# A change to a kernel

A Trainium2 kernel in Tile. Each change is traced through the code before it is run; then its result is given, and at the end why.

## The inputs

From the reference program:

~~~python
D_MODEL = 1024
BATCH = 1
SEQ = 1024
DEPTH = 1
CHUNK = 64
D_SHORT = D_MODEL
D_CONF = D_MODEL
SHORT_K = 3
CONF_K = 31
D_FF = -(-8 * D_MODEL // (3 * 256)) * 256
N_MOD = 6
EPS = 1e-6
LN_EPS = 1e-5
SPLITS = (D_SHORT, 2 * D_SHORT, 3 * D_SHORT,
          3 * D_SHORT + D_CONF, 3 * D_SHORT + 2 * D_CONF,
          3 * D_SHORT + 2 * D_CONF + D_MODEL)
D_IN = 3 * D_SHORT + 2 * D_CONF + 2 * D_MODEL
kernel_name = 'hybrid_shortconv_conformer_gated_block'
_drawn_inputs = setup_inputs
def setup_inputs(seed: int = 0) -> dict:
    key = jax.random.key(seed)
    ks = jax.random.split(key, 20)
    n = jax.random.normal
    d = D_MODEL
    return {
        'x': n(ks[0], (BATCH, SEQ, d), jnp.float32),
        'c': n(ks[1], (BATCH, d), jnp.float32),
        'w_ada': n(ks[2], (DEPTH, d, N_MOD * d), jnp.float32) * (0.5 * d ** -0.5),
        'b_ada': n(ks[3], (DEPTH, N_MOD * d), jnp.float32) * 0.02,
        'norm_mix_g': 1.0 + 0.05 * n(ks[4], (DEPTH, d), jnp.float32),
        'w_in': n(ks[5], (DEPTH, d, D_IN), jnp.float32) * d ** -0.5,
        'conv_short_w': n(ks[6], (DEPTH, SHORT_K, D_SHORT), jnp.float32) * SHORT_K ** -0.5,
        'w_short_out': n(ks[7], (DEPTH, D_SHORT, d), jnp.float32) * D_SHORT ** -0.5,
        'conv_conf_w': n(ks[8], (DEPTH, CONF_K, D_CONF), jnp.float32) * CONF_K ** -0.5,
        'conv_conf_b': n(ks[9], (DEPTH, D_CONF), jnp.float32) * 0.02,
        'conf_ln_g': 1.0 + 0.05 * n(ks[10], (DEPTH, D_CONF), jnp.float32),
        'conf_ln_b': n(ks[11], (DEPTH, D_CONF), jnp.float32) * 0.02,
        'w_conf_out': n(ks[12], (DEPTH, D_CONF, d), jnp.float32) * D_CONF ** -0.5,
        'w_o': n(ks[13], (DEPTH, d, d), jnp.float32) * d ** -0.5,
        'norm_ffn_g': 1.0 + 0.05 * n(ks[14], (DEPTH, d), jnp.float32),
        'w_ffn_in': n(ks[15], (DEPTH, d, 2 * D_FF), jnp.float32) * d ** -0.5,
        'w_ffn_out': n(ks[16], (DEPTH, D_FF, d), jnp.float32) * D_FF ** -0.5,
        'final_norm_g': 1.0 + 0.05 * n(ks[17], (d,), jnp.float32),
    }
def setup_inputs(seed=0):
    import zlib
    import numpy as np
    out = dict(_drawn_inputs(seed))
    spreads = {}
    factors = {'norm_mix_g': 3.012,
     'conv_conf_b': 25.169,
     'conf_ln_g': 46.514,
     'conf_ln_b': 64.0,
     'norm_ffn_g': 4.231}
    for name, (base, spread) in spreads.items():
        noise = np.random.default_rng([zlib.crc32(name.encode()), seed]).standard_normal(out[name].shape)
        drawn = base * np.exp(spread * noise) if base else spread * noise
        out[name] = __import__('jax').numpy.asarray(drawn.astype(out[name].dtype))
    for name, factor in factors.items():
        out[name] = (out[name] * factor).astype(out[name].dtype)
    return out
~~~

## The kernel

This version passes the check below.

~~~python
from contextlib import ExitStack
import numpy as np
import concourse.bass as bass
import concourse.tile as tile
from concourse import mybir
from concourse._compat import with_exitstack
F32 = mybir.dt.float32
F32R = mybir.dt.float32r
AF = mybir.ActivationFunctionType
ALU = mybir.AluOpType
P = 128
D = 1024
T = 1024
H = 512
KC = D // P
DFF = 2816
FC = DFF // P
SK = 3
CK = 31
EPS = 1e-6
LN_EPS = 1e-5
V_GMIX, V_GFFN, V_GFIN, V_LNG, V_LNB, V_CB = (8 * i for i in range(6))
V_SW = 48
V_CW = V_SW + SK * KC
V_ADA = V_CW + CK * KC
NV = V_ADA + 48
ADA_ORDER = [b for k in range(KC) for b in (8 + k, k)] + list(range(16, 48))
LEAD = 7
X1_AT = 2
AHEAD = 2
PAIRS = [
    ("p", 0), ("g", ("b", 2), ("b", 3)), ("p", 1), ("u", 3), ("q", 0), ("g", ("b", 4), ("b", 5)), ("p", 2), ("u", 4),
    ("p", 3), ("g", ("b", 6), ("b", 7)), ("q", 2), ("u", 5), ("p", 4), ("g", ("a", 0), ("a", 1)), ("p", 5), ("u", 6),
    ("q", 4), ("p", 6), ("p", 7), ("u", 7), ("q", 6), ("g", ("a", 2), ("a", 3)),
    ("g", ("a", 4), ("a", 5)), ("g", ("a", 6), ("a", 7)),
]
CONV_READS = 66
NORM_AT = 2
LAG = 2
POOL_LAST = (0, 3, 5)
PRODUCTS = "1265734"
GROUP, GROUPS = 3, 3
REST = 2 * GROUP * GROUPS
PIECES = [(0, 512), (512, 256), (768, 256)]
FILL = 264
@with_exitstack
def block_kernel(ctx: ExitStack, tc: tile.TileContext, xT, c, vecs, ada, w_first, w_plain, w_duals,
                 w_short, w_conf, w_o, w_fi, w_fo, w_last, outT):
    nc = tc.nc
    def pool(name, bufs, **kw):
        return ctx.enter_context(tc.tile_pool(name=name, bufs=bufs, **kw))
    def open_pool(name, bufs, stack=None, **kw):
        p = tc.tile_pool(name=name, bufs=bufs, reuse_waits="tile", **kw)
        return p, (stack.enter_context(p) if stack else p.__enter__())
    def close(*pools):
        for p, _ in reversed(pools):
            p.__exit__(None, None, None)
    cp = pool("const", 1)
    fill = pool("fill", 1)
    tp = pool("t", 58)
    rawp = pool("raw", 3)
    whp = pool("wh", 3)
    wlp = pool("wl", 3)
    psp = pool("ps", 6, space=bass.MemoryType.PSUM)
    ps2p = pool("ps2", 2, space=bass.MemoryType.PSUM)
    dram = pool("scratch", 1, space=bass.MemoryType.DRAM)
    gsp = pool("gs", 6)
    phase_1 = [open_pool("uc", 8), open_pool("diff", 1)]
    ucp, diffp = (p for _, p in phase_1)
    rawbp = pool("raw_b", 2, side="right")
    def ps_tile(name):
        return psp.tile([P, H], F32, tag="ps", name=name)
    def ps2_tile(name):
        return ps2p.tile([P, H], F32, tag="ps2", name=name)
    def hl_tile(name, dt=F32R):
        return tp.tile([P, H], dt, tag="t", name=name)
    def s_tile(name, dt=F32):
        return hl_tile(name, dt)
    def g_tile(name):
        return gsp.tile([P, H], F32, tag="gs", name=name)
    def f32(t):
        return t.bitcast(F32)
    halves = (slice(0, H), slice(H, T))
    nc.gpsimd.memset(fill.tile([P, FILL], F32, name="fill"), 0.0)
    vec = cp.tile([P, NV], F32, name="vec")
    cs = cp.tile([P, D], F32, name="cs")
    ones = cp.tile([P, P], F32, name="ones")
    nc.vector.memset(ones, 1.0)
    eps1 = cp.tile([P, 1], F32, name="eps1")
    nc.vector.memset(eps1, EPS)
    eps2 = cp.tile([P, 1], F32, name="eps2")
    nc.vector.memset(eps2, LN_EPS)
    mod = cp.tile([P, 48], F32, name="mod")
    aff1 = cp.tile([P, KC], F32, name="aff1")
    aff2 = cp.tile([P, KC], F32, name="aff2")
    wsum = cp.tile([P, CK // 2 * KC], F32, name="wsum")
    def col(base, k):
        return vec[:, base + k : base + k + 1]
    def modc(i):
        return mod[:, i : i + 1]
    raws = [rawp] * 3 + [rawbp] * 2
    def raw_tile(n=1024):
        raws.append(raws.pop(0))
        return raws[-1].tile([P, 1024], F32, tag="raw", name="raw")[:, :n]
    def load(src, n=1024):
        raw = raw_tile(n)
        nc.sync.dma_start(raw, src)
        return raw
    def weights(src, n=1024, after=(), lo_engine=nc.vector):
        return split_w(load(src, n), n, after, lo_engine)
    def split_w(raw, n, after=(), lo_engine=nc.vector):
        wh = whp.tile([P, 1024], F32R, tag="wh", name="wh")[:, :n]
        wl = wlp.tile([P, 1024], F32R, tag="wl", name="wl")[:, :n]
        with ExitStack() as order:
            for ins in after:
                order.enter_context(tc.issue_after(ins))
            nc.scalar.copy(wh, raw)
            lo_engine.tensor_tensor(wl, raw, f32(wh), ALU.subtract)
        return wh, wl
    def dual_units(mats, n, early=False, eng=nc.vector):
        a = {}
        def get(*blocks):
            for b in blocks:
                a[b] = load(mats[("11", "12", "21", "22").index(b)], n)
        def unit(m):
            if early:
                get(*{"1": ("11",), "2": ("12",), "6": ("21", "22", "11"), "3": ("12",), "4": ("22",)}.get(m, ()))
            elif m == "1":
                get("11", "12", "21", "22")
            if m in "12":
                return split_w(a["1" + m], n, (), eng)
            if m == "6":
                a["s1"] = a["22"] if early else raw_tile(n)
                eng.tensor_tensor(a["s1"], a["21"], a["22"], ALU.add)
                eng.tensor_tensor(a["21"], a["21"], a["11"], ALU.add)
                eng.tensor_tensor(a["11"], a["11"], a["s1"], ALU.add)
            elif m == "3":
                eng.tensor_tensor(a["12"], a["12"], a["11"], ALU.add)
            return split_w(a[{"6": "11", "5": "s1", "7": "21", "3": "12", "4": "22"}[m]], n, (), eng)
        return {m: (lambda m=m: unit(m)) for m in PRODUCTS}
    plan = [(w_first[k], LEAD * P) for k in range(KC)]
    plan += [(w_plain[0], 1024)]
    for d in range(len(PAIRS) // 2):
        units = dual_units([w_duals[d, m] for m in range(4)], 1024, eng=nc.gpsimd)
        plan += [units[m] for m in PRODUCTS]
    plan += [(w_short[k], 1024, (), nc.gpsimd) for k in range(KC)]
    plan += [(w[k], 1024) for w in (w_conf, w_o) for _ in range(2) for k in range(KC)]
    ready = []
    def next_w(ahead=AHEAD):
        fetch(ahead + 1)
        return ready.pop(0)
    def fetch(n):
        while plan and len(ready) < n:
            unit = plan.pop(0)
            ready.append(unit() if callable(unit) else weights(*unit))
    def modulation(i, raw=None):
        b = ADA_ORDER[i]
        if raw is None:
            raw = load(ada[i])
        else:
            nc.sync.dma_start(raw, ada[i])
        nc.vector.tensor_tensor_reduce(
            out=raw, in0=raw, in1=cs, scale=1.0, scalar=col(V_ADA, b),
            op0=ALU.mult, op1=ALU.add, accum_out=modc(b),
        )
    def affine(dst, k, sc, g):
        nc.vector.scalar_tensor_tensor(
            out=dst[:, k : k + 1], in0=modc(sc + k), scalar=1.0, in1=col(g, k),
            op0=ALU.add, op1=ALU.mult,
        )
    def mm3(outs, wsl, w, xs, first, last, again=False):
        wh, wl = w[0][:, wsl], w[1][:, wsl]
        for ps, (xh, xl) in zip(outs, xs):
            nc.tensor.matmul(ps, wh, xh, start=first, stop=False, skip_group_check=again)
            nc.tensor.matmul(ps, wh, xl, start=False, stop=False, skip_group_check=again)
        for ps, (xh, _) in zip(outs, xs):
            mm3.ins = nc.tensor.matmul(ps, wl, xh, start=False, stop=last, skip_group_check=again).ins
    def col_block(w, act, hs, name):
        outs = [ps_tile(f"{name}{h}") for h in hs]
        for k in range(KC):
            mm3(outs, slice(k * P, k * P + P), w, [act[k][h] for h in hs], k == 0, k == KC - 1)
        return outs
    def product(banks, m, t, evac=None, between=None, y_tile=ps2_tile):
        w = next_w()
        b = {"1": "x", "6": "x", "7": "x", "4": "x", "2": "y", "5": "z", "3": "z"}[m]
        n = len(t)
        for p in range(2):
            if m in "125":
                banks[b, p] = (y_tile if b == "y" else ps_tile)(b)
            ps = banks[b, p]
            for k in range(n):
                c0 = (p * n + k) * P
                mm3([ps], slice(c0, c0 + P), w, [t[k]], m in "125" and k == 0, k == n - 1, m in "6734")
            if evac:
                evac(p, m, ps)
            if between and p == 0:
                between()
    def split(src, tile_of, name):
        hi, lo = tile_of(name + "h", dt=F32R), tile_of(name + "l", dt=F32R)
        nc.scalar.copy(hi, src)
        split.ins = nc.vector.tensor_tensor(lo, src, f32(hi), ALU.subtract).ins
        return hi, lo
    def t_pair(name):
        return hl_tile(name + "h"), hl_tile(name + "l")
    def t_split(src, hi, lo):
        nc.scalar.copy(hi, src)
        nc.vector.tensor_tensor(lo, src, f32(hi), ALU.subtract)
    def minus(out, a, b):
        nc.vector.scalar_tensor_tensor(out=out, in0=a, scalar=-1.0, in1=b, op0=ALU.mult, op1=ALU.subtract)
    def rstd_start(ss, eps, name, n=H, tile_of=g_tile):
        r, t = tile_of(name + "r")[:, :n], tile_of(name + "t")[:, :n]
        ss = ss[:, :n]
        nc.scalar.activation(t, ss, AF.Ln, bias=eps)
        exp = nc.scalar.activation(r, t, AF.Exp, scale=-0.5)
        return ss, eps, r, t, exp.ins
    def rstd_end(ss, eps, r, t, exp):
        nc.vector.scalar_tensor_tensor(out=t, in0=r, scalar=-0.5, in1=r, op0=ALU.mult, op1=ALU.mult)
        nc.vector.scalar_tensor_tensor(out=t, in0=ss, scalar=eps, in1=t, op0=ALU.add, op1=ALU.mult)
        nc.vector.scalar_tensor_tensor(out=r, in0=t, scalar=1.5, in1=r, op0=ALU.add, op1=ALU.mult)
        return r
    def rstd(*args):
        return rstd_end(*rstd_start(*args))
    def load_ln(ins):
        with tc.issue_after(ins):
            nc.scalar.activation(cp.tile([P, 1], F32, name="ln"), ones[:, :1], AF.Ln)
    def modulate(src, r, scale, shift, name):
        begin = nc.vector.scalar_tensor_tensor(out=src, in0=src, scalar=scale, in1=r, op0=ALU.mult, op1=ALU.mult)
        hi, lo = hl_tile(name + "h"), hl_tile(name + "l")
        act = nc.scalar.activation(hi, src, AF.Identity, bias=shift)
        last = nc.vector.scalar_tensor_tensor(
            out=lo, in0=src, scalar=shift, in1=f32(hi), op0=ALU.add, op1=ALU.subtract
        )
        nc.scalar.activation(src, src, AF.Identity, bias=shift)
        modulate.ins = begin.ins, act.ins, last.ins
        return hi, lo
    def first_operands(act, n=2):
        return [(next_w(), act(k)) for k in range(n)]
    def row_blocks(act, n, name, ops=(), unit=lambda k: next_w()):
        outs = [(ps_tile if o < 6 else ps2_tile)(f"{name}{o}") for o in range(n)]
        ops = list(ops)
        for k in range(KC):
            if k == len(ops):
                xs = act(k)
                ops.append((unit(k), xs))
            if k == KC - 2:
                continue
            for o in range(n):
                for kk in range(KC - 2, KC) if k == KC - 1 else (k,):
                    w, xs = ops[kk]
                    mm3([outs[o]], slice(o * P, o * P + P), w, [xs], kk == 0, kk == KC - 1)
        return outs
    x = {}
    def squares_x(h):
        for k in range(KC):
            x[k, h] = s_tile(f"x{k}{h}")
            nc.sync.dma_start(x[k, h], xT[k, :, halves[h]])
            sq = g_tile("sq")
            nc.scalar.activation(sq, x[k, h], AF.Square, scale=1.0 / 32.0)
            if k == 0:
                acc = sq
            else:
                eng = nc.gpsimd if h else nc.vector
                eng.tensor_tensor(acc, acc, sq, ALU.add)
        return acc
    def norm_start(acc, name, n=H, tile_of=g_tile, ss_tile=ps_tile):
        ss = ss_tile("ss")
        nc.tensor.matmul(ss[:, :n], ones, acc, start=True, stop=True)
        return rstd_start(ss, eps1, name, n, tile_of)
    u = []
    gate_dram = {(b, j): dram.tile([P, T], F32, name=f"gate_{b}{j}") for b in "ab" for j in range(KC)}
    def uc_tile(name, n=T + CK - 1, dt=F32):
        return ucp.tile([P, T + CK - 1], dt, tag="uc", name=name)[:, :n]
    def u_tile(j):
        t = uc_tile(f"u{j}")
        nc.gpsimd.memset(t[:, : CK - 1], 0.0)
        return t
    def glu(j, h, gl, vc):
        if h == 0:
            u.append(u_tile(j))
        sig = g_tile("sig")
        nc.scalar.activation(sig, gl, AF.Sigmoid)
        nc.vector.tensor_tensor(u[j][:, CK - 1 + h * H : CK - 1 + (h + 1) * H], vc, sig, ALU.mult)
    def gate(b, j, h, ps):
        sig = g_tile("sig")
        nc.scalar.activation(sig, ps, AF.Sigmoid)
        nc.scalar.dma_start(gate_dram[b, j][:, halves[h]], sig)
    hT = [[None, None] for _ in range(KC)]
    rx_0 = rstd_end(*norm_start(squares_x(0), "rx0"))
    nc.sync.dma_start(cs, c.to_broadcast([P, D]))
    nc.sync.dma_start(vec, vecs)
    silu = nc.scalar.activation(cs, cs, AF.Silu)
    load_ln(silu.ins)
    def lead_w(k):
        return weights(w_first[k], LEAD * P, modulate.ins[:1], nc.gpsimd if k > X1_AT + 2 else nc.vector)
    def act_x(k, h):
        nonlocal rx_1
        if h == 0:
            with ExitStack() as after:
                if k:
                    after.enter_context(tc.issue_after(modulate.ins[0]))
                for i in range(2 * k, 2 * k + 2):
                    modulation(i, ucp.tile([P, T + CK - 1], F32, tag="uc", name="ada")[:, :D])
            affine(aff1, k, 8, V_GMIX)
        hT[k][h] = modulate(x[k, h], rx_1 if h else rx_0, aff1[:, k : k + 1], modc(k), f"h{k}{h}")
        if h == 0:
            if k == X1_AT:
                rx_1 = squares_x(1)
            elif k == X1_AT + 2:
                with tc.issue_after(mm3.ins), tc.issue_after(modulate.ins[1]):
                    rx_1 = norm_start(rx_1, "rx1", ss_tile=ps2_tile)
            elif k == X1_AT + 3:
                with tc.issue_after(modulate.ins[2]):
                    rx_1 = rstd_end(*rx_1)
        return hT[k][h]
    rx_1 = None
    for h in range(2):
        lead = row_blocks(lambda k: act_x(k, h), LEAD, "lead", **({} if h else {"unit": lead_w}))
        for j in range(LEAD // 2):
            glu(j, h, lead[2 * j], lead[2 * j + 1])
        gate("b", 0, h, lead[-1])
    KH = KC // 2
    th = {m: [None] * KH for m in PRODUCTS}
    t2 = []
    for k in range(KH):
        (b11, b12), (b21, b22) = ((x[i, 0], x[i, 1]) for i in (k, k + KH))
        th["1"][k], th["2"][k], th["3"][k] = hT[k][0], hT[k + KH][0], hT[k + KH][1]
        nc.vector.tensor_tensor(b11, b11, b12, ALU.subtract)
        t2 = hl_tile("t2", dt=F32)
        minus(t2, b11, b22)
        th["6"][k] = t_pair("t2")
        t_split(t2, *th["6"][k])
        minus(b21, t2, b21)
        nc.vector.tensor_tensor(b12, b22, b12, ALU.subtract)
    for h, ps in enumerate(col_block(next_w(), hT, (0, 1), "gb")):
        gate("b", 1, h, ps)
    for m, i, h in (("5", 0, 0), ("7", 0, 1), ("4", KH, 0)):
        for k in range(KH):
            th[m][k] = t_pair("t")
            t_split(x[k + i, h], *th[m][k])
    sc = [None] * KC
    q_dram = {}
    def q_store(j):
        for h in range(2):
            s = uc_tile("qs", T, F32R)
            nc.scalar.copy(s[:, :H], sc[j][:, halves[h]])
            nc.gpsimd.tensor_tensor(s[:, H:], sc[j][:, halves[h]], f32(s[:, :H]), ALU.subtract)
            q_dram[j, h] = dram.tile([P, T], F32, name=f"q{j}{h}")
            nc.sync.dma_start(q_dram[j, h], f32(s))
    def short_conv(j, p):
        sc[j] = uc_tile(f"sc{j}", T)
        nc.scalar.activation(sc[j], p[:, :T], AF.Copy, scale=col(V_SW, j))
        for s in range(1, SK):
            nc.vector.scalar_tensor_tensor(
                out=sc[j], in0=p[:, s : s + T], scalar=col(V_SW + s * KC, j), in1=sc[j], op0=ALU.mult, op1=ALU.add
            )
    reads = []
    def plus(out, ps, b):
        reads.append(nc.vector.tensor_tensor(out, ps, b, ALU.add).ins)
    def minus_times(out, a, b):
        nc.vector.scalar_tensor_tensor(out=out, in0=a, scalar=-1.0, in1=b, op0=ALU.mult, op1=ALU.mult)
    def win_evac(pairs):
        st = [{} for _ in pairs]
        def start(e, kind, j):
            if kind == "u":
                u.append(u_tile(j))
                e["b"] = [u[j][:, CK - 1 + h * H : CK - 1 + (h + 1) * H] for h in range(2)]
            elif kind == "p":
                e["p"] = uc_tile(f"p{j}", T + SK - 1)
                nc.gpsimd.memset(e["p"][:, : SK - 1], 0.0)
                e["b"] = [e["p"][:, SK - 1 + h * H : SK - 1 + (h + 1) * H] for h in range(2)]
            elif kind == "g":
                e["t"] = [uc_tile("sig", T) for _ in range(2)]
                e["b"], e["c"] = ([t[:, s] for s in halves] for t in e["t"])
        def evac(i, m, ps):
            kind, j, *rest = pairs[i]
            e = st[i]
            if m == "1":
                start(e, kind, j)
                if kind == "q":
                    e["b"] = [g_tile("m")]
            if m == "6" and kind == "q":
                e["b"].append(g_tile("v"))
            if m in "16":
                nc.scalar.copy(e["b"][m == "6"], ps)
            elif m in "23":
                h = m == "3"
                b = e["b"][h]
                plus(b, ps, b)
                if kind == "u" and h:
                    nc.vector.tensor_tensor(b, b, e["z"], ALU.mult)
                elif kind == "p" and h:
                    minus_times(b, e["z"], b)
                elif kind == "q":
                    nc.vector.tensor_tensor(sc[j][:, halves[h]], b, sc[j][:, halves[h]], ALU.mult)
                elif kind == "g":
                    nc.scalar.activation(b, b, AF.Sigmoid)
            elif m == "5":
                e["z"] = e["c"][1] if kind == "g" else g_tile("z")
                nc.scalar.copy(e["z"], ps)
            elif m == "7":
                plus(e["z"], ps, e["z"])
                if kind in "ug":
                    nc.scalar.activation(e["z"], e["z"], AF.Sigmoid, scale=-1.0)
                elif kind == "q":
                    minus_times(sc[j + 1][:, halves[1]], e["z"], sc[j + 1][:, halves[1]])
            else:
                if kind in "ug":
                    sig = e["c"][0] if kind == "g" else g_tile("sig")
                    nc.scalar.activation(sig, ps, AF.Sigmoid, scale=-1.0)
                if kind == "u":
                    nc.vector.tensor_tensor(e["b"][0], e["b"][0], sig, ALU.mult)
                elif kind == "p":
                    minus_times(e["b"][0], ps, e["b"][0])
                    short_conv(j, e["p"])
                elif kind == "q":
                    minus_times(sc[j + 1][:, halves[0]], ps, sc[j + 1][:, halves[0]])
                    for i in range(2):
                        q_store(j + i)
                else:
                    for g, t in zip((j, *rest), e["t"]):
                        nc.scalar.dma_start(gate_dram[g], t)
        return evac
    qT = [[None, None] for _ in range(KC)]
    def q_load(j, h):
        qT[j][h] = t_pair(f"q{j}{h}")
        for t, s in zip(qT[j][h], halves):
            nc.sync.dma_start(f32(t), q_dram[j, h][:, s])
    taps = vec[:, V_CW : V_CW + CK // 2 * 2 * KC].rearrange("p (j two k) -> p j two k", two=2, k=KC)
    nc.vector.tensor_tensor(wsum.rearrange("p (j k) -> p j k", k=KC), taps[:, :, 0], taps[:, :, 1], ALU.add)
    cv_dram = [dram.tile([P, T], F32, name=f"cv{j}") for j in range(KC)]
    NE = (T + CK - 1) // 2
    TAPS = CK // 2 * 3 + 2
    def conv(j):
        eo = u[j].rearrange("p (n two) -> p n two", two=2)
        ev, od = eo[:, :, 0], eo[:, :, 1]
        diff = diffp.tile([P, T + CK - 1], F32, tag="diff", name="diff")
        d, e = diff[:, :NE], diff[:, NE : 2 * NE - 1]
        with tc.issue_after(reads[j * CONV_READS // KC]):
            nc.vector.tensor_tensor(d, ev, od, ALU.subtract)
            nc.vector.tensor_tensor(e, ev[:, 1:], od[:, : NE - 1], ALU.subtract)
        a0, a1 = ps2_tile("c0"), ps2_tile("c1")
        n = 0
        def tap(out, src, s, wt, acc):
            nonlocal n
            n += 1
            with tc.issue_after(reads[(j * TAPS + n) * CONV_READS // (KC * TAPS)]):
                nc.vector.scalar_tensor_tensor(
                    out=out, in0=src[:, s : s + H], scalar=wt, in1=acc, op0=ALU.mult, op1=ALU.add
                )
        nc.scalar.activation(a0, od[:, :H], AF.Copy, scale=wsum[:, j : j + 1])
        for s in range(1, CK // 2 + 1):
            last = s == CK // 2
            tap(a0, od, s, col(V_CW + 2 * s * KC, j) if last else wsum[:, s * KC + j : s * KC + j + 1], a0)
        for s in range(CK // 2):
            tap(a1, e, s, col(V_CW + (2 * s + 1) * KC, j), a1 if s else a0)
        for s in range(CK // 2 + 1):
            tap(a0, d, s, col(V_CW + 2 * s * KC, j), a0)
        for i, a in enumerate((a0, a1)):
            nc.scalar.activation(eo[:, : H, i], a, AF.Identity, bias=col(V_CB, j))
        nc.scalar.dma_start(cv_dram[j], u[j][:, :T])
    cv = []
    def ln_mean():
        tot = diffp.tile([P, T + CK - 1], F32, tag="diff", name="tot")[:, :T]
        for j in range(KC):
            cv.append(uc_tile(f"cv{j}", T))
            nc.sync.dma_start(cv[j], cv_dram[j])
            if j:
                nc.vector.tensor_tensor(tot, tot if j > 1 else cv[0], cv[j], ALU.add)
        nc.vector.tensor_scalar(tot, tot, 1.0 / D, None, ALU.mult)
        for h in range(2):
            mps = ps_tile("mu")
            nc.tensor.matmul(mps, ones, tot[:, halves[h]], start=True, stop=True)
            nc.scalar.copy(tot[:, halves[h]], mps)
        return tot
    def ln_squares():
        sqs = [None, None]
        for j in range(KC):
            nc.vector.tensor_tensor(cv[j], cv[j], mu, ALU.subtract)
            for h in range(2):
                sq = g_tile("sq")
                nc.scalar.activation(sq, cv[j][:, halves[h]], AF.Square, scale=1.0 / 32.0)
                if j == 0:
                    sqs[h] = sq
                else:
                    nc.vector.tensor_tensor(sqs[h], sqs[h], sq, ALU.add)
        return sqs
    def ln_rstd(sqs):
        rl = []
        for h in range(2):
            vps = ps_tile("var")
            nc.tensor.matmul(vps, ones, sqs[h], start=True, stop=True)
            rl.append(rstd(vps, eps2, f"rl{h}"))
        return rl
    n_duals = len(PAIRS) // 2
    for d in range(n_duals):
        banks, evac = {}, win_evac(PAIRS[2 * d : 2 * d + 2])
        for i, m in enumerate(PRODUCTS):
            product(banks, m, th[m], evac, y_tile=ps_tile)
            if d == n_duals - 1:
                for n in range(4 * i, min(4 * i + 4, 2 * KC)):
                    q_load(n // 2, n % 2)
    for j in range(KC):
        conv(j)
    ma = {}
    for j in range(KC):
        for h, ps in enumerate(col_block(next_w(), qT, (0, 1), "ya")):
            ga = g_tile("ga")
            nc.gpsimd.dma_start(ga, gate_dram["a", j][:, halves[h]])
            ma[j, h] = s_tile(f"ma{j}{h}")
            nc.vector.tensor_tensor(ma[j, h], ps, ga, ALU.mult)
        if j == 1:
            mu = ln_mean()
            sqs = ln_squares()
        if j == 6:
            rl = ln_rstd(sqs)
        modulation(16 + j)
    def act_b(k, h):
        z = cv[k][:, halves[h]]
        nc.vector.tensor_tensor(z, z, rl[h], ALU.mult)
        nc.scalar.activation(z, z, AF.Silu, bias=col(V_LNB, k), scale=col(V_LNG, k))
        modulation(24 + KC * h + k)
        return split(z, s_tile, "zs")
    mg = [[None, None] for _ in range(KC)]
    def join(o, h, g):
        nc.vector.tensor_tensor(g, g, ma[o, h], ALU.add)
        mg[o][h] = split(g, hl_tile, f"mg{o}{h}")
    ops = ()
    for h in range(2):
        yb = row_blocks(lambda k: act_b(k, h), KC, "yb", ops)
        if h == 0:
            ops = first_operands(lambda k: act_b(k, 1))
        gs = []
        for o in range(KC):
            g = g_tile("gb")
            nc.gpsimd.dma_start(g, gate_dram["b", o][:, halves[h]])
            nc.vector.tensor_tensor(g, yb[o], g, ALU.mult)
            gs.append(g)
            if o >= 4:
                join(o - 4, h, gs[o - 4])
        for o in range(KC - 4, KC):
            join(o, h, gs[o])
    x1 = [None] * KC
    x1_dram = [dram.tile([P, T], F32, name=f"x1_dram{j}") for j in range(KC)]
    def mix(j, h):
        xr = g_tile("xr")
        nc.gpsimd.dma_start(xr, xT[j, :, halves[h]])
        (o,) = col_block(next_w(), mg, (h,), "mix")
        if h == 0:
            x1[j] = ucp.tile([P, T + CK - 1], F32, tag="uc", name=f"x1{j}")[:, :T]
        dst = x1[j][:, halves[h]]
        nc.vector.scalar_tensor_tensor(out=dst, in0=o, scalar=modc(16 + j), in1=xr, op0=ALU.mult, op1=ALU.add)
        nc.gpsimd.dma_start(x1_dram[j][:, halves[h]], dst)
        sq = nc.scalar.activation(xr, dst, AF.Square, scale=1.0 / 32.0)
        if j == KC - 1:
            load_ln(sq.ins)
        if j == 0:
            sums[h] = xr
        else:
            nc.vector.tensor_tensor(sums[h], sums[h], xr, ALU.add)
    def h2_of(k, h, r2, hi_lo=None):
        t = x1[k][:, halves[h]]
        nc.vector.scalar_tensor_tensor(out=t, in0=t, scalar=aff2[:, k : k + 1], in1=r2, op0=ALU.mult, op1=ALU.mult)
        if hi_lo:
            hi, lo = hi_lo
            nc.scalar.activation(hi, t, AF.Identity, bias=modc(24 + k))
            nc.vector.scalar_tensor_tensor(
                out=lo, in0=t, scalar=modc(24 + k), in1=f32(hi), op0=ALU.add, op1=ALU.subtract
            )
        nc.scalar.activation(t, t, AF.Identity, bias=modc(24 + k))
        return t
    ts = {m: [None] * (KC // 2) for m in PRODUCTS}
    def norm_2_first():
        r2 = rstd_end(*norm_start(sums[0], "r2"))
        for k in range(KC):
            ts["12"[k // KH]][k % KH] = hl = t_pair(f"h2{k}")
            h2_of(k, 0, r2, hl)
    def norm_2_last(r2):
        r2 = rstd_end(*r2)
        t2 = []
        for k in range(KH):
            h2_of(k, 1, r2)
            b22 = h2_of(k + KH, 1, r2)
            b11, b12 = (x1[k][:, s] for s in halves)
            nc.vector.tensor_tensor(b11, b11, b12, ALU.subtract)
            t2.append(hl_tile("t2", dt=F32))
            minus(t2[k], b11, b22)
            ts["6"][k] = t_pair("t2")
            t_split(t2[k], *ts["6"][k])
        for k in range(KH):
            ts["5"][k] = t_pair("t1")
            t_split(x1[k][:, halves[0]], *ts["5"][k])
        for k in range(KH):
            b12, b22 = x1[k][:, halves[1]], x1[k + KH][:, halves[1]]
            nc.vector.tensor_tensor(b12, b22, b12, ALU.subtract)
            ts["7"][k] = t_pair("t3")
            t_split(b12, *ts["7"][k])
        for k in range(KH):
            ts["3"][k] = t_pair("b22")
            t_split(x1[k + KH][:, halves[1]], *ts["3"][k])
        b21 = [x1[k + KH][:, halves[0]] for k in range(KH)]
        for k in range(KH):
            minus(b21[k], t2[k], b21[k])
        for k in range(KH):
            ts["4"][k] = t_pair("t4")
            t_split(b21[k], *ts["4"][k])
    sums = {}
    for h in range(2):
        for j in range(KC):
            mix(j, h)
            if h == 1 and j == 0:
                for k in range(KC):
                    affine(aff2, k, 32, V_GFFN)
                norm_2_first()
    N_IN = FC // 2
    in_units = [dual_units([w_fi[d, m] for m in range(4)], 1024, d < 2) for d in range(N_IN)]
    in_order = [(d, m) for d in range(2) for m in "12"] + [(d, m) for d in range(2) for m in PRODUCTS[2:]]
    in_order += [(d, m) for d in range(2, N_IN) for m in PRODUCTS]
    plan += [in_units[d][m] for d, m in in_order]
    ha = {}
    in_banks = [{} for _ in range(N_IN)]
    def in_tile(d, m):
        if m == "1" or (m == "6" if d == 0 else m == "5" and d > 1):
            return g_tile("g" + m)
        return hl_tile("g" + m, dt=F32) if d == 0 else gip.tile([P, H], F32, tag="g", name="g" + m)
    def in_evac(d):
        def evac(p, m, ps):
            f = 2 * d + p
            if m in "165":
                ha[f, m] = t = in_tile(d, m)
                nc.scalar.copy(t, ps)
            elif m == "2":
                nc.vector.tensor_tensor(ha[f, "1"], ps, ha[f, "1"], ALU.add)
            elif m == "7":
                t = ha[f, "5"]
                nc.vector.tensor_tensor(t, ps, t, ALU.add)
                nc.scalar.activation(t, t, AF.Silu, scale=-1.0)
            elif m == "3":
                t = ha[f, "6"]
                nc.vector.tensor_tensor(t, ps, t, ALU.add)
                nc.vector.tensor_tensor(t, t, ha[f, "5"], ALU.mult)
            else:
                t = gip.tile([P, H], F32, tag="g", name="g4")
                nc.scalar.activation(t, ps, AF.Silu, scale=-1.0)
                nc.vector.tensor_tensor(t, t, ha[f, "1"], ALU.mult)
                ha[f, "4"] = t
        return evac
    hid_dram = {}
    def store(key, src):
        s = stagep.tile([P, T], F32R, tag="stage", name="stage")
        t_split(src, s[:, :H], s[:, H:])
        hid_dram[key] = dram.tile([P, T], F32R, name="hid" + "_".join(map(str, key)))
        nc.gpsimd.dma_start(hid_dram[key], s)
    def hid_set(d):
        (b11, b12), (b21, b22) = ((ha[2 * d + p, "4"], ha[2 * d + p, "6"]) for p in range(2))
        if 2 * d >= REST:
            for p, half in enumerate(((b11, b12), (b21, b22))):
                for h in range(2):
                    store((2 * d + p, h), half[h])
            return
        store((d, "1"), b11)
        store((d, "2"), b21)
        t2 = gip.tile([P, H], F32, tag="g", name="t2")
        nc.vector.tensor_tensor(b11, b11, b12, ALU.subtract)
        minus(t2, b11, b22)
        store((d, "6"), t2)
        store((d, "5"), b11)
        nc.vector.tensor_tensor(b12, b22, b12, ALU.subtract)
        store((d, "7"), b12)
        store((d, "3"), b22)
        minus(b21, t2, b21)
        store((d, "4"), b21)
    def t_load(key):
        hl = t_pair("t")
        for t, s in zip(hl, halves):
            nc.gpsimd.dma_start(t, hid_dram[key][:, s])
        return hl
    to = {}
    def group_load(g, m):
        to[g, m] = [t_load((g * GROUP + i, m)) for i in range(GROUP)]
    def in_product(d, m):
        product(in_banks[d], m, ts[m], in_evac(d), y_tile=ps_tile if d == 1 else ps2_tile)
        if d == N_IN - 1:
            group_load(0, m)
    def norm_2_start():
        nonlocal r2
        r2 = norm_start(sums[1], "r2")
    r2 = None
    product(in_banks[0], "1", ts["1"], in_evac(0), norm_2_start)
    for d, m in in_order[1:4]:
        in_product(d, m)
    norm_2_last(r2)
    close(*phase_1)
    raws.append(open_pool("raw_a", 1, side="right", stack=ctx)[1])
    x1ap = open_pool("x1a", 2, side="right", stack=ctx)[1]
    phase_2 = [open_pool("gi", 7), open_pool("stage", 3, side="right")]
    gip, stagep = (p for _, p in phase_2)
    for d, m in in_order[4:]:
        in_product(d, m)
        if m == PRODUCTS[-1]:
            if 2 <= d < 6:
                for i in range(40 + 2 * (d - 2), 42 + 2 * (d - 2)):
                    modulation(i, x1ap.tile([P, T], F32, tag="x1", name="ada"))
            hid_set(d)
    ng2 = cp.tile([P, KC], F32, name="ng2")
    nc.vector.tensor_scalar(ng2, mod[:, 40:48], -1.0, None, ALU.mult)
    x1 = [x1ap.tile([P, T], F32, tag="x1", name=f"x1{j}") for j in range(2)]
    for j in range(2):
        nc.gpsimd.dma_start(x1[j], x1_dram[j])
    close(*phase_2)
    x1bp = open_pool("x1b", 6, stack=ctx)[1]
    x1 += [x1bp.tile([P, T], F32, tag="x1", name=f"x1{j}") for j in range(2, KC)]
    for j in (4, 5, 2, 3, 6, 7):
        nc.gpsimd.dma_start(x1[j], x1_dram[j])
    def out_evac(d):
        def evac(p, m, ps):
            low = m in "574"
            j = 2 * d + p + 4 * low
            dst = x1[j][:, halves[m in "6537"]]
            nc.vector.scalar_tensor_tensor(
                out=dst, in0=ps, scalar=ng2[:, j : j + 1] if low else modc(40 + j), in1=dst, op0=ALU.mult, op1=ALU.add
            )
        return evac
    hid = {}
    n = 2 * GROUP * P
    for g in range(GROUPS):
        for d in range(2):
            units = dual_units([w_fo[g, d, m] for m in range(4)], n)
            plan += [units[m] for m in PRODUCTS]
    for g in range(GROUPS):
        for d in range(2):
            banks = {}
            for m in PRODUCTS:
                product(banks, m, to[g, m], out_evac(d))
                if d == 0 and m == "1":
                    if g < GROUPS - 1:
                        for q in PRODUCTS:
                            group_load(g + 1, q)
                    else:
                        for h in range(2):
                            for f in range(REST, FC):
                                hid[f, h] = t_load((f, h))
    ws = {}
    for f in range(REST, FC, 2):
        for oh in range(2):
            raw = load(w_last[(f - REST) // 2, oh])
            for d in range(2):
                ws[f + d, oh] = t_pair("lw")
                t_split(raw[:, d * H : (d + 1) * H], *ws[f + d, oh])
    LAST = len(PIECES) - 1
    def wide_tile(name):
        return hl_tile(name, dt=F32)
    def on_pool(i, j):
        return i < LAST or j in POOL_LAST
    def piece_out(i, j):
        at, n = PIECES[i]
        h, off = at // H, at % H
        o = ps_tile("y")[:, :n]
        for f in range(REST, FC):
            xs = tuple(t[:, off : off + n] for t in hid[f, h])
            c0 = (j % 4) * P
            mm3([o], slice(c0, c0 + P), ws[f, j // 4], [xs], f == REST, f == FC - 1)
        dst = x1[j][:, at : at + n]
        evac = nc.vector.scalar_tensor_tensor(out=dst, in0=o, scalar=modc(40 + j), in1=dst, op0=ALU.mult, op1=ALU.add)
        piece_out.ins = evac.ins
        sq = wide_tile("sq")[:, :n]
        act = nc.scalar.activation(sq, dst, AF.Square, scale=1.0 / 32.0)
        if i == LAST and j == KC - 1:
            load_ln(act.ins)
        if on_pool(i, j):
            nc.scalar.activation(dst, dst, AF.Copy, scale=col(V_GFIN, j))
        sqs.append(sq)
    def piece_sum(i, j):
        with tc.issue_after(piece_out.ins):
            nc.vector.tensor_tensor(sqs[0], sqs[0], sqs[j], ALU.add)
    def piece_scale(i, rf):
        at, n = PIECES[i]
        m = H // n
        for j in range(0, KC, m):
            ys = wide_tile("y") if m > 1 else x1[j][:, at : at + n]
            ys = ys.rearrange("p (m n) -> p m n", n=n)
            for d in range(m):
                y, src = ys[:, d], x1[j + d][:, at : at + n]
                if on_pool(i, j + d):
                    nc.gpsimd.tensor_tensor(y, src, rf, ALU.mult)
                else:
                    nc.vector.scalar_tensor_tensor(
                        out=y, in0=src, scalar=col(V_GFIN, j + d), in1=rf, op0=ALU.mult, op1=ALU.mult
                    )
            nc.sync.dma_start(outT[j : j + m, :, at : at + n].rearrange("m p n -> p m n"), ys)
    def piece_norm(i, acc):
        return norm_start(acc, "rf", PIECES[i][1], wide_tile)
    for i in range(len(PIECES)):
        acc, sqs = sqs[0] if i else None, []
        lag = LAG if i == LAST else 0
        for j in range(KC):
            piece_out(i, j)
            if j > lag:
                piece_sum(i, j - lag)
            if i and j == NORM_AT:
                norm = piece_norm(i - 1, acc)
            if i and j == NORM_AT + 3:
                with tc.issue_after(piece_out.ins):
                    rf = rstd_end(*norm)
                piece_scale(i - 1, rf)
        for j in range(KC - lag, KC):
            piece_sum(i, j)
    piece_scale(LAST, rstd_end(*piece_norm(LAST, sqs[0])))
def _chunks(v):
    return v.reshape(-1, P).T
def _cols(w, blocks):
    w = w.reshape(KC, P, -1, P).transpose(2, 1, 0, 3)
    return np.ascontiguousarray(w[blocks]).reshape(len(blocks), P, KC * P)
def _duals(w, rows, ks):
    w = w.reshape(w.shape[0] // P, P, -1, P)
    n = len(rows[0]) // 2
    return np.stack([
        w[list(k)][:, :, list(r)].reshape(len(k), P, n, 2, P).transpose(2, 1, 3, 0, 4).reshape(n, P, -1)
        for r in rows for k in ks
    ], axis=1)
def kernel(**inputs):
    import concourse.bacc as bacc
    from concourse.bass_utils import run_bass_kernel_spmd
    i = {k: np.asarray(v) for k, v in inputs.items()}
    x = i["x"].reshape(T, D)
    vecs = np.concatenate(
        [_chunks(i[n].reshape(-1)) for n in ("norm_mix_g", "norm_ffn_g", "final_norm_g", "conf_ln_g", "conf_ln_b",
                                             "conv_conf_b", "conv_short_w", "conv_conf_w", "b_ada")],
        axis=1,
    )
    w_in = i["w_in"][0]
    j = list(range(KC))
    bs, cc, vs, vc, gl, ga, gb = ([8 * n + m for m in j] for n in range(7))
    n = LEAD // 2
    lead = [b for m in j[:n] for b in (gl[m], vc[m])] + gb[:1]
    at = {"u": lambda m: (vc[m], gl[m]), "p": lambda m: (cc[m], vs[m]), "q": lambda m: (bs[m], bs[m + 1]),
          "g": lambda *gs: [(ga if b == "a" else gb)[m] for b, m in gs]}
    pairs = [at[kind](*a) for kind, *a in PAIRS]
    w_fi, w_fo = i["w_ffn_in"][0], i["w_ffn_out"][0]
    arrays = {
        "xT": x.T.reshape(KC, P, T),
        "c": i["c"],
        "vecs": vecs,
        "ada": i["w_ada"][0].reshape(D, 48, P).transpose(1, 2, 0)[ADA_ORDER],
        "w_first": w_in.reshape(KC, P, -1, P)[:, :, lead].reshape(KC, P, LEAD * P),
        "w_plain": _cols(w_in, gb[1:2]),
        "w_duals": _duals(w_in, list(zip(*pairs)), [range(KC // 2), range(KC // 2, KC)]),
        "w_short": _cols(i["w_short_out"][0], j),
        "w_conf": i["w_conf_out"][0].reshape(KC, P, D),
        "w_o": _cols(i["w_o"][0], j),
        "w_fi": _duals(w_fi, [[FC + f for f in range(FC)], list(range(FC))], [range(KC // 2), range(KC // 2, KC)]),
        "w_fo": np.stack([_duals(w_fo, [range(4), range(4, 8)], [range(f, f + 2 * GROUP, 2), range(f + 1, f + 2 * GROUP, 2)])
                          for f in range(0, REST, 2 * GROUP)]),
        "w_last": w_fo[REST * P :].reshape(-1, 2, P, 2, H).transpose(0, 3, 2, 1, 4).reshape(-1, 2, P, 1024),
    }
    nc = bacc.Bacc("TRN2", target_bir_lowering=False, num_devices=1, dynamic_dma_scratch_size=4096)
    feeds, args = {}, []
    for name, a in arrays.items():
        feeds[f"in_{name}"] = np.ascontiguousarray(a)
        args.append(nc.dram_tensor(f"in_{name}", a.shape, F32, kind="ExternalInput").ap())
    args.append(nc.dram_tensor("outT", (KC, P, T), F32, kind="ExternalOutput").ap())
    with tile.TileContext(nc) as tc:
        block_kernel(tc, *args)
    r = run_bass_kernel_spmd(nc, [feeds], core_ids=[0])
    out = r.results[0]["outT"]
    return np.ascontiguousarray(out.reshape(D, T).T).reshape(1, T, D)
~~~

## The check

Each version is built for the chip and then run in the instruction-level simulator with its race detector on. The run must end, and the outputs must be finite and agree with the reference within bounds. A version can fail by a data race, a semaphore race, a deadlock, NaN or inf, wrong values, a read of memory that it has not written, or a refusal by the build. The simulator fills memory that was never written with NaN and refuses most reads of bytes that still belong to an earlier tile. Tile gives a tile its slot at its first write; tiles of one tag take their slots in the order in which the code first writes them, while other ready work may be reordered; a deadlock over slots is found when the kernel is built.

## Change 1, to the kernel above

~~~diff
--- before.py
+++ after.py
@@ -458,25 +458,28 @@
         for i, a in enumerate((a0, a1)):
             nc.scalar.activation(eo[:, : H, i], a, AF.Identity, bias=col(V_CB, j))
         nc.scalar.dma_start(cv_dram[j], u[j][:, :T])
+        for h in range(2):
+            if j == 0:
+                nc.scalar.copy(tot[h], u[j][:, halves[h]])
+            else:
+                nc.vector.tensor_tensor(tot[h], tot[h], u[j][:, halves[h]], ALU.add)
     cv = []
+    tot = [hl_tile(f"tot{h}", dt=F32) for h in range(2)]
     def ln_mean():
-        tot = diffp.tile([P, T + CK - 1], F32, tag="diff", name="tot")[:, :T]
+        mu = []
+        for h in range(2):
+            mps = ps_tile("mu")
+            nc.tensor.matmul(mps, ones, tot[h], start=True, stop=True)
+            nc.scalar.activation(tot[h], mps, AF.Copy, scale=1.0 / D)
+            mu.append(tot[h])
+        return mu
+    def ln_squares():
+        sqs = [None, None]
         for j in range(KC):
             cv.append(uc_tile(f"cv{j}", T))
             nc.sync.dma_start(cv[j], cv_dram[j])
-            if j:
-                nc.vector.tensor_tensor(tot, tot if j > 1 else cv[0], cv[j], ALU.add)
-        nc.vector.tensor_scalar(tot, tot, 1.0 / D, None, ALU.mult)
-        for h in range(2):
-            mps = ps_tile("mu")
-            nc.tensor.matmul(mps, ones, tot[:, halves[h]], start=True, stop=True)
-            nc.scalar.copy(tot[:, halves[h]], mps)
-        return tot
-    def ln_squares():
-        sqs = [None, None]
-        for j in range(KC):
-            nc.vector.tensor_tensor(cv[j], cv[j], mu, ALU.subtract)
             for h in range(2):
+                nc.vector.tensor_tensor(cv[j][:, halves[h]], cv[j][:, halves[h]], mu[h], ALU.subtract)
                 sq = g_tile("sq")
                 nc.scalar.activation(sq, cv[j][:, halves[h]], AF.Square, scale=1.0 / 32.0)
                 if j == 0:
@@ -508,18 +511,19 @@
             nc.gpsimd.dma_start(ga, gate_dram["a", j][:, halves[h]])
             ma[j, h] = s_tile(f"ma{j}{h}")
             nc.vector.tensor_tensor(ma[j, h], ps, ga, ALU.mult)
-        if j == 1:
+        if j == 0:
             mu = ln_mean()
             sqs = ln_squares()
-        if j == 6:
+        if j == 5:
             rl = ln_rstd(sqs)
         modulation(16 + j)
     def act_b(k, h):
         z = cv[k][:, halves[h]]
         nc.vector.tensor_tensor(z, z, rl[h], ALU.mult)
         nc.scalar.activation(z, z, AF.Silu, bias=col(V_LNB, k), scale=col(V_LNG, k))
+        hl = split(z, s_tile, "zs")
         modulation(24 + KC * h + k)
-        return split(z, s_tile, "zs")
+        return hl
     mg = [[None, None] for _ in range(KC)]
     def join(o, h, g):
         nc.vector.tensor_tensor(g, g, ma[o, h], ALU.add)
~~~

### Trace

1. Hunks in order.
- End of `conv(j)`: adds a ScalarE copy (j = 0) or a VectorE add (j > 0) of `u[j][:, halves[h]]` into `tot[h]`.
- `tot` becomes two [128, 512] fp32 tiles of tag "t" (pool `tp`, 58 slots). It was one tile of tag "diff".
- `ln_mean`: matmul of `ones` with `tot[h]` into a "ps" bank, then `activation(tot[h], mps, AF.Copy, scale=1.0 / D)`.
- `ln_squares`: takes over the `cv[j]` loads (tag "uc", 8 slots) and subtracts `mu[h]` per half.
- Short-out loop: `ln_mean` and `ln_squares` move from j == 1 to j == 0, `ln_rstd` from j == 6 to j == 5 (tags "gs", "ps").
- `act_b`: `split` now comes before `modulation`.

2. Name and values. `tot` is assigned after `conv` is defined but before `for j in range(KC): conv(j)`, so the name resolves. After the two Identity activations into `eo[:, : H, i]`, `u[j][:, :T]` holds the interleaved conv output, the same bytes stored to `cv_dram[j]`. `halves[h]` covers 0:512 and 512:1024 of it. The copy at j = 0 writes all of `tot[h]` before the first add reads it. The ones matmul sums over partitions, and the scale 1/1024 now follows the sum. The mean is the same up to rounding. Operands: fp32 SBUF for ScalarE and VectorE, PSUM read by ScalarE, 512 columns in one bank, `start=True`. All are legal.

3. Order of first writes in tag "t", in code order: the four `x`/`hT` groups, the `t2` tiles, the `th` pairs, `qT` (32 tiles, loaded in the last dual), then `tot[0]`, `tot[1]` (in `conv(0)`), then `ma[0,0]`, `ma[0,1]` and onward. So `tot` takes slots after all 32 `qT` tiles, and no `ma` can be written before `tot`.

4. Can `tot` get two slots? During the last dual, `th` holds 7 products × 4 × 2 = 56 tiles. `hT` is in `th["1"]`, `th["2"]`, `th["3"]` for three quarters. The remaining `hT[k][1]`, k < 4, die after the "gb" block. Last dual, i = 0: product "1" frees 8 tiles, and `q_load` for n = 0..3 takes 8. The same holds for i = 1, 2, 3 (n up to 15). After i = 3: `th` 24 + `qT` 32 = 56, two free. `tot` makes 58. Products "7", "3", "4" then free 24 more and need no new "t" tile. So `tot` is written at about i = 3 of the last dual, d = 11.

5. What waits on that? `u[0]` is read by the copy into `tot[h]`, so its "uc" slot is not released until `tot` has a slot. Every `tot += u[j]` follows the copy, so no `u[j]` is released before that point. In the passing version, `u[j]` was released after `nc.scalar.dma_start(cv_dram[j], u[j][:, :T])`. That needed only `conv(j)`, which is ready work that may run during the duals. The lines `tc.issue_after(reads[j * CONV_READS // KC])` place it there: `conv(0)` after `reads[0]`, and `conv(7)` after `reads[57]` of 72 (three `plus` calls × 2 pairs × 12 duals).

6. Question: do the duals fit in 8 "uc" slots with every `u[j]` held? `glu` runs for j in `range(LEAD // 2)` = 0..2, so `u0`, `u1`, `u2` hold 3 slots before d = 0. The `ada` tiles are dead by then.
- d = 0, pairs ("p", 0), ("g", b2, b3): product "1" writes `p0` and the first `sig` tile, and "5" writes the second `sig`. "4" writes `sc0` while reading `p0`. Peak 3 + 4 = 7. Left afterwards: u0, u1, u2, sc0 = 4.
- d = 1, ("p", 1), ("u", 3): `p1`, `u3`, `sc1`, peak 7. Left: u0..u3, sc0, sc1 = 6.
- d = 2, ("q", 0), ("g", b4, b5): the two `sig` tiles make 8 by product "5". At product "4", p = 0 is the q pair, and `q_store(0)` writes `uc_tile("qs", T, F32R)`, a ninth tile.

7. Who can release a slot at that point?
- `sc0` is read by the `qs` copies, so it waits on `qs`. `sc1` waits likewise, through `q_store(1)`.
- The second `sig` tile gets its first half from `activation(sig, ps, AF.Sigmoid, scale=-1.0)` at m = "4", p = 1, and is then stored. The first `sig` tile is complete after "3" and is stored by `nc.scalar.dma_start(gate_dram[g], t)`. Neither depends on `qs` by data. With reordering of ready work, both can be stored and freed.

So d = 2 may pass. Left afterwards: u0..u3 = 4, once the four `qs` tiles are stored. The suspicion does not close here, so the count goes on.

8. Further duals.
- d = 3, ("p", 2), ("u", 4): peak 4 + p2, u4, sc2 = 7. Left: u0..u4, sc2 = 6.
- d = 4, ("p", 3), ("g", b6, b7): `p3`, `sig` A = 8 at product "1". At product "5", p = 1, `nc.scalar.copy(e["z"], ps)` with `e["z"] = e["c"][1]` is the first write of `sig` B, a ninth tile.

Holders at that moment:
- `u0`..`u4` wait on `tot`.
- `sc2` is next read in d = 5, ("q", 2), and is freed by `q_store`. Its `qs` tiles come after `sig` B in the tag's write order.
- `p3` is read by `short_conv`, whose output `sc3` is first written after `sig` B in the tag's order.
- `sig` A gets its last writes at "3" and is then stored, with no data dependence on `sig` B.

The "5" bank waits for its copy, and product "7" accumulates into other banks. Product "3", p = 1, accumulates onto `banks["z", 1]`, which the blocked copy has yet to read. That write must follow the read, so "3" cannot run, and `sig` A never completes. No slot is freed.

9. The cycle. `sig` B of d = 4 needs a "uc" slot. A slot needs a `u[j]` released, which needs `tot` written. `tot` is written after `qT` in tag "t". `qT` needs 32 slots, with only 2 free until the first product of the last dual frees its `th` tiles, and `q_load` reads `q_dram[6]` and `q_dram[7]`, made in d = 10. Both lie behind d = 4. Reordering cannot help either: even at d = 9 `u0`..`u7` alone would fill all 8 slots while d = 10 needs `sc6`, `sc7`, `qs` and `sig` tiles. The cycle is certain on every schedule.

10. Remaining places.
- "t" in the short-out loop: `qT` 32 + `ma` 16 + `tot` 2 = 50 of 58.
- "gs": `sqs` 2, with `rstd` tiles r, t twice, gives a peak of at most 4 before `ga`. `sqs[0]` and the first t die in between, so 6 slots suffice.
- `cv[j]` is loaded before its subtract in the same loop trip.
- `act_b`: `split` and `modulation` touch different tiles, so the swap alters only order.

11. Weighing. Values, operands and first writes are sound. The tie of the `u[j]` lifetimes to a tile that tag "t" can write only after `qT` closes a slot cycle in pool "uc", by d = 4 at the latest. A deadlock over slots is found at build time, before any simulation. The forecast is a deadlock.

Verdict before the run: it deadlocks (chance of passing: 4 in 100).

### Result

The version deadlocked.

~~~text
DeadlockException: Deadlock detected!
Tile q01h_3826 (needed by I-3828, InstDMACopy from kernel.py::427) is waiting for a slot of tag 't' of pool 't' (bufs=58); all of that tag's slots are held by h00h_191, h00l_192, h10h_231, h10l_232, h20h_271, h20l_272, h30h_350, h30l_351, h40h_390, h40l_391, h41h_721, h41l_722, h50h_436, h50l_437, h51h_754, h51l_755, h60h_479, h60l_480, h61h_787, h61l_788, h70h_498, h70l_499, h71h_799, h71l_800, q00h_3822, q00l_3823, t2h_873, t2h_882, t2h_891, t2h_900, t2l_874, t2l_883, t2l_892, t2l_901, th_1002, th_1006, th_1010, th_966, th_970, th_974, th_978, th_982, th_986, th_990, th_994, th_998, tl_1003, [cut]
Tile raw_2435 (needed by I-2436, InstDMACopy from kernel.py::107) is waiting for a slot of tag 'raw' (without tag= or offset=, a tile's tag is its name) of pool 'raw_b' (bufs=2); all of that tag's slots are held by raw_2189, raw_2191.
Tile sig_2057 (needed by I-2155, InstTensorCopy from kernel.py::399) is waiting for a slot of tag 'uc' of pool 'uc' (bufs=8); all of that tag's slots are held by p3_2040, sc2_2000, sig_2056, u0_551, u1_556, u2_561, u3_1306, u4_1812.
Tile wh_2302 (needed by I-2304, InstTensorCopy from kernel.py::117) is waiting for a slot of tag 'wh' (without tag= or offset=, a tile's tag is its name) of pool 'wh' (bufs=3); all of that tag's slots are held by wh_2123, wh_2156, wh_2267.
Tile raw_2439 (needed by I-2440, InstDMACopy from kernel.py::107) is waiting for a slot of tag 'raw' (without tag= or offset=, a tile's tag is its name) of pool 'raw' (bufs=3); all of that tag's slots are held by raw_2193, raw_2263, raw_2433.
If the tiles on a line above must be live at the same time, raise bufs= for their tag or give some of them another tag.
  line 865, in kernel: with tile.TileContext(nc) as tc:
~~~

## Trying a fix

Steps 8 and 9 found it: `sig_2057` is `sig` B of d = 4, and tag 'uc' is held by `p3_2040`, `sc2_2000`, `sig_2056` and `u0_551` to `u4_1812`. A repair must give `tot` its first write before the duals, ahead of `qT`.

~~~diff
--- before.py
+++ after.py
@@ -460,10 +460,9 @@
         nc.scalar.dma_start(cv_dram[j], u[j][:, :T])
         for h in range(2):
-            if j == 0:
-                nc.scalar.copy(tot[h], u[j][:, halves[h]])
-            else:
-                nc.vector.tensor_tensor(tot[h], tot[h], u[j][:, halves[h]], ALU.add)
+            nc.vector.tensor_tensor(tot[h], tot[h], u[j][:, halves[h]], ALU.add)
     cv = []
     tot = [hl_tile(f"tot{h}", dt=F32) for h in range(2)]
+    for acc in tot:
+        nc.vector.memset(acc, 0.0)
     def ln_mean():
         mu = []
~~~

The memsets run in code order after the `th` pairs and before `qT`, so `tot` takes the two slots that 56 `th` tiles leave of 58, and each `u[j]` is freed soon after its conv. New risk: no spare "t" slot remains. In the last dual each of the first four products frees 8 tiles for 8 `qT` tiles, so the count closes at exactly 58. Adding to zero keeps the sums. A pass is likely. Chance of passing: 88 in 100.

The patched version passed the check.

The pass confirms that an early first write of `tot` breaks the slot cycle; the patched version was not run on a chip. The patch cures the fault. It gives up the early load of the first `qT` pair into the two spare "t" slots, and ScalarE's copy at j = 0, now a VectorE add. Keeping that copy after the memsets should also do, but no run tested the hunks alone. The "must" above is too strict: a first write before the duals is one repair, and a tag whose slots do not wait behind `qT` would break the same link if SBUF has room, though no run tried it.

## Why change 1 failed

The rule that decides comes from the check: a tile gets its slot at its first write, and first writes within a tag follow code order. Before the change, the last read of `u[j]` was the `cv_dram[j]` store, which needed no "t" slot, so `uc` slots came back during the duals.

On a chip. The build stops while the instructions are being ordered, so no program exists and nothing reaches a chip.

The trace in hindsight. Step 8 decided it: its holders and the blocked second `sig` are those that the build reported. Steps 3, 5 and 9 supplied the link through `tot` and `qT`. The result settles the doubt in step 7: dual 2 got its slots, since the build stopped only at dual 4. It also refines step 4: the first `qT` pair took the two free "t" slots before the last dual, and the totals there still hold.

To carry over. When a change makes a new tile read from tiles of a tight tag, find where its first write falls in its own tag's code order. Then recount the tight tag's slots with the tiles that are read held until that write can happen.
